# A change to a kernel

A Trainium2 kernel in Tile for eight cores. Each change is traced through the code before it is run; then its result is given, and at the end why.

## The inputs

From the reference program:

~~~python
D_MODEL = 1024
BATCH = 1
SEQ = 512
DEPTH = 2
N_META = 16
MLA_HEADS = 8
MLA_Q_RANK = 256
MLA_KV_RANK = 128
MLA_NOPE = 64
MLA_ROPE = 32
MLA_V = 64
ROPE_THETA = 10000.0
ATT_BLOCK = 128
DN_HEADS = 4
DN_DK = 128
DN_DV = 128
DN_CONV = 4
DN_CHUNK = 64
CV_CH = 512
CV_WIDTH = 31
D_FF = 2816
N_EXPERTS = 8
TOP_K = 2
D_FF_EXPERT = 1408
ALPHA = (2 * DEPTH) ** 0.25
BETA = (8 * DEPTH) ** -0.25
EPS = 1e-6
NEG_INF = -1e30
MLA_QK = MLA_NOPE + MLA_ROPE
DN_QKV = 2 * DN_HEADS * DN_DK + DN_HEADS * DN_DV
IN_SIZES = (MLA_Q_RANK, MLA_KV_RANK, MLA_ROPE, DN_QKV, DN_HEADS * DN_DV, DN_HEADS, DN_HEADS, CV_CH, CV_CH, D_MODEL, D_MODEL, D_MODEL)
IN_COLS = sum(IN_SIZES)
kernel_name = 'hybrid_gated_mla_deltanet_conformer_moe'
~~~

The reference program's inputs, by name, type and shape, before any split over the cores:

~~~text
x: bfloat16 [1, 512, 1024]
meta_tokens: bfloat16 [16, 1024]
w_in: bfloat16 [2, 1024, 6568]
mla_q_norm: bfloat16 [2, 256]
mla_w_uq: bfloat16 [2, 256, 768]
mla_kv_norm: bfloat16 [2, 128]
mla_w_ukv: bfloat16 [2, 128, 1024]
dn_conv_w: bfloat16 [2, 4, 1536]
dn_a_log: bfloat16 [2, 4]
dn_dt_bias: bfloat16 [2, 4]
dn_o_norm: bfloat16 [2, 128]
cv_dw_w: bfloat16 [2, 31, 512]
cv_dw_b: bfloat16 [2, 512]
cv_ln_g: bfloat16 [2, 512]
cv_ln_b: bfloat16 [2, 512]
w_br_mla: bfloat16 [2, 512, 1024]
w_br_dn: bfloat16 [2, 512, 1024]
w_br_cv: bfloat16 [2, 512, 1024]
w_mix_out: bfloat16 [2, 1024, 1024]
ln1_g: bfloat16 [2, 1024]
ln1_b: bfloat16 [2, 1024]
ln2_g: bfloat16 [2, 1024]
ln2_b: bfloat16 [2, 1024]
ffn_w_gate: bfloat16 [1, 1024, 2816]
ffn_w_up: bfloat16 [1, 1024, 2816]
ffn_w_down: bfloat16 [1, 2816, 1024]
moe_w_router: bfloat16 [1, 1024, 8]
moe_w_gate: bfloat16 [1, 8, 1024, 1408]
moe_w_up: bfloat16 [1, 8, 1024, 1408]
moe_w_down: bfloat16 [1, 8, 1408, 1024]
~~~

## The kernel

This version passes the check below. Parts that the changes do not touch are left out, as marked.

~~~python
import numpy as np
import ml_dtypes
import concourse.bass as bass
from concourse import mybir
BF = mybir.dt.bfloat16
HF = mybir.dt.float16
F32 = mybir.dt.float32
I32 = mybir.dt.int32
AF = mybir.ActivationFunctionType
OP = mybir.AluOpType
AX = mybir.AxisListType
G8 = [list(range(8))]
ALPHA = 4.0 ** 0.25
EPS = 1e-6
CORES = ("core_a", "core_b", "hbm")
O_Z, O_B, O_A, O_CA, O_CB, O_G = 1952, 2464, 2468, 2472, 2984, 3496
DBG = None
def input_shard_spec():
    return {
        "x": (None, CORES, None),
        "mla_w_uq": (None, None, CORES),
        "mla_w_ukv": (None, None, CORES),
        "ffn_w_gate": (None, None, CORES),
        "ffn_w_up": (None, None, CORES),
        "moe_w_gate": (None, CORES, None, None),
        "moe_w_up": (None, CORES, None, None),
        "moe_w_down": (None, CORES, None, None),
    }
def _consts():
# ... lines 30 to 38 left out
    id2 = np.concatenate([np.tile(np.eye(64), (2, 1)), np.zeros((128, 64))], 1)
# ... lines 40 to 61 left out
    valid = np.concatenate([valid, np.broadcast_to(valid[:, 0:1], (2, 32, 5))], 1)
    return dict(
        cb=cb.reshape(128, -1), cm=cm.reshape(128, -1), cf=cf.reshape(128, -1), mt=mt.astype(np.float32),
        cs=cs.reshape(8 * 80, 32).astype(np.float32), eye=eye.astype(np.float32),
# ... lines 66 to 68 left out
def kernel(tc, ins, outs):
    nc = tc.nc
    out = outs[0]
    V, S, P, T, Y = nc.vector, nc.scalar, nc.gpsimd, nc.tensor, nc.sync
    C = {k: nc.inline_tensor(v, name="c_" + k) for k, v in _consts().items()}
# ... lines 74 to 79 left out
    def drain(g):
        for _ in g:
            pass
    def zip_(*gs):
        gs = list(gs)
        while gs:
            for g in list(gs):
                try:
                    next(g)
                except StopIteration:
                    gs.remove(g)
            yield
    def merge(main, fill):
        for _ in main:
            next(fill, None)
            yield
    def delay(g, n):
        for _ in range(n):
            yield
        yield from g
    es = contextlib.ExitStack()
    with es:
        es.enter_context(tc.manual_schedule())
        cp = es.enter_context(tc.sbuf_pool(name="const", bufs=1))
        wp = es.enter_context(tc.sbuf_pool(name="wts", bufs=1))
        ap = es.enter_context(tc.sbuf_pool(name="act", bufs=1))
        pb = es.enter_context(tc.psum_pool(name="pb", bufs=2))
        ps = es.enter_context(tc.psum_pool(name="ps", bufs=1))
        pd = es.enter_context(tc.psum_pool(name="pd", bufs=3))
        def dn(dt=F32):
            return pd.tile([128, 512 if dt == F32 else 1024], dt, name="dn", tag="dn")
        def big():
            return pb.tile([128, 1024], F32, name="big", tag="big")
        def sm(dt=F32):
            return ps.tile([128, 512 if dt == F32 else 1024], dt, name="sm", tag="sm")
        def mm(o, l, r, st=True, sp=True):
            T.matmul(o, lhsT=l, rhs=r, start=st, stop=sp)
        def tap(name, a):
            if DBG == name:
                p, f = a.shape[0], a.free_size()
                P.dma_start(out=out[0, 0:p, 0:f], in_=a)
        x0 = ap.tile([80, 1024], BF, name="x0", tag="gR")
        Y.dma_start(out=x0[16:80, :], in_=ins["x"][0])
        Y.dma_start(out=x0[0:16, :], in_=ins["meta_tokens"][:, :])
        cm_ = cp.tile([128, 3, 128], BF, name="cm")
        S.dma_start(out=cm_[:], in_=C["cm"][:, :].rearrange("p (a b) -> p a b", a=3))
        identb, mneg, onesb = [cm_[:, i] for i in range(3)]
        cb = cp.tile([128, 9, 128], HF, name="cb")
        ident, ones, id2, sl, upi, b8, b32, b128, mean = [cb[:, i] for i in range(9)]
        cf = cp.tile([128, 4, 128], F32, name="cf")
        ut, msgn, onesf, idf = [cf[:, i] for i in range(4)]
        mt = cp.tile([128, 528], F32, name="mt")
        cst = cp.tile([80, 32], F32, name="cst")
        hot = cp.tile([128, 8], F32, name="hot")
        valid = cp.tile([128, 5], F32, name="valid")
        def load_consts():
            Y.dma_start(out=cb[:], in_=C["cb"][:, :].rearrange("p (a b) -> p a b", a=9))
            Y.dma_start(out=cst[:], in_=C["cs"][bass.ds(pid * 80, 80), :])
        def load_consts2():
            Y.dma_start(out=valid[:], in_=C["valid"][bass.ds(pid % 2 * 128, 128), :])
            Y.dma_start(out=cf[:], in_=C["cf"][:, :].rearrange("p (a b) -> p a b", a=4))
        def load_consts3():
            Y.dma_start(out=mt[:], in_=C["mt"][:, :])
            Y.dma_start(out=hot[:], in_=C["eye"][bass.ds(pid, 1), :].rearrange("o (p f) -> (o p) f", f=8))
        flight = []
        def wload(o, i):
            d = Y.dma_start(out=o, in_=i)
            if len(flight) >= 3:
                tc.add_manual_dep(d.ins, flight[-3].ins.name, mybir.DependencyInfo(mybir.DependencyClass.Sync, mybir.DependencyReason.DATA), reason="bounded prefetch")
            flight.append(d)
        def bc(a, n, ax):
            a = a.unsqueeze(ax)
            sh = list(a.shape)
            sh[ax] = n
            return a.to_broadcast(sh)
        def load_params():
            pr = ap.tile([128, 2, 128], BF, name="pr", tag="d_zg")
            prc = ap.tile([4, 2, 3, 128], BF, name="prc", tag="tb")
# ... lines 158 to 170 left out
            alog = cp.tile([128, 4], BF, name="alog")
            for i, n in enumerate(["dn_a_log", "dn_dt_bias"]):
                S.dma_start(out=alog[:, 2 * i:2 * i + 2], in_=ins[n][:, bass.ds(pact // 2, 1)].rearrange("a b -> (a b)").partition_broadcast(128))
            return pr, prc, alog
        ci = {nm: ap.tile([128, 292], HF, name="ci" + nm) for nm in "kqv"}
        hc = ap.tile([128, 560], HF, name="hc")
        hx = ap.tile([128, 8, 544], HF, name="hx")
        cgx = ap.tile([128, 8, 528], HF, name="cgx")
# ... lines 179 to 181 left out
        V.memset(hc[:, 540:560], 0.0)
        V.memset(hx[:, :, 0:16], 0.0)
        hres = ap.tile([128, 8, 80], F32, name="hres", tag="hres")
        hown = ap.tile([128, 8, 80], HF, name="hown", tag="hown")
        x0v = []
        for h in range(2):
            pt = dn(BF)
            for k in range(4):
                T.transpose(pt[:, k * 80:(k + 1) * 80], x0[:, (4 * h + k) * 128:(4 * h + k + 1) * 128], identb[0:80, 0:80])
            x0v.append(pt[:, 0:320].rearrange("p (k x) -> p k x", k=4))
            V.tensor_copy(hown[:, 4 * h:4 * h + 4, :], x0v[h])
        def res0():
            for h in range(2):
                V.tensor_copy(hres[:, 4 * h:4 * h + 4, :], x0v[h])
        def gather(o, i):
            with tc.collective(replica_groups=G8, shared_outs=[o], sems=1) as cc:
                (r,) = cc.sems
                n = cc.remote_dma_broadcast_einops(o, i, remote_sem=r, repeat="R p f -> S p R f")
                cc.wait_inc(r, n, acquire=[o])
        def gather_tok(own, gx, pad=0):
            n0 = own.shape[2] - 64
            xv = gx[:, :, pad + 16:pad + 528].rearrange("p k (r x) -> p k r x", r=8)
            with tc.collective(replica_groups=G8, shared_outs=[xv], sems=1) as cc:
                n = cc.remote_dma_broadcast_einops(xv, own[:, :, n0:n0 + 64], remote_sem=cc.sems[0], repeat="R p k x -> S p k R x")
                cc.wait_inc(cc.sems[0], n, acquire=[xv])
            if n0:
                V.tensor_copy(gx[:, :, pad:pad + 16], own[:, :, 0:16])
            return gx
        def load_params2():
            pr = cp.tile([128, 2, 128], BF, name="pr2")
            P.memset(pr[:], 0.0)
            for i, n in enumerate(["cv_ln_g", "cv_ln_b"]):
                for l in range(2):
                    Y.dma_start(out=pr[4 * i:4 * i + 4, l, :].rearrange("q (r p) -> q r p", r=8),
                                in_=ins[n][l].rearrange("(r q p) -> q r p", r=8, q=4))
            for i, n in enumerate(["ln1_g", "ln1_b", "ln2_g", "ln2_b"]):
                Y.dma_start(out=pr[8 + 8 * i:16 + 8 * i, :, :], in_=ins[n][:, :].rearrange("l (a b) -> a l b", a=8))
            return pr
        def prep_params(l, pr, prc, alog):
            pt = dn(BF)
            T.transpose(pt[:, 0:128], pr[:, l, :], identb)
            for g in range(3):
                T.transpose(pt[:, 128 + 4 * g:132 + 4 * g], prc[:, l, g, :], identb[0:4, 0:4])
            prt = cp.tile([128, 34], F32, name=f"prt{l}")
            V.tensor_copy(prt[:, 0:12], pt[:, 128:140])
            V.tensor_copy(prt[:, 12:34], pt[:, 12:34])
            negA = cp.tile([128, 2], F32, name=f"negA{l}")
            S.activation(negA[:, 0:1], alog[:, l:l + 1], AF.Exp)
            V.tensor_scalar(negA[:, 0:1], negA[:, 0:1], -1.0, None, op0=OP.mult)
            S.copy(negA[:, 1:2], alog[:, 2 + l:3 + l])
            return prt, negA
        def prep_taps(prt, negA):
            dg = {}
            wst = cp.tile([128, 16, 64], HF, name="wst")
            for nm, pc in (("k", 4), ("q", 0), ("v", 8)):
                dg[nm] = cp.tile([128, 4, 128], HF, name="dg" + nm)
            def fill():
                for eng, nm, pc in ((V, "k", 4), (P, "q", 0), (P, "v", 8)):
                    for j in range(4):
                        eng.tensor_scalar(dg[nm][:, j, :], ident, prt[:, pc + j:pc + j + 1], None, op0=OP.mult)
                    if nm != "q":
                        yield
                for m in range(16):
                    P.tensor_scalar(wst[:, m, :], id2[:, 0:64], prt[:, 12 + m:13 + m], 0.5, op0=OP.mult, op1=OP.mult)
            return prt, negA, dg, wst, fill()
        def load_mixer_weights(l):
            w = ins["w_in"][l]
            W = {}
            kp = "(k p) n -> p k n"
            W["a"] = wp.tile([128, 8, 416], BF, name="wa")
            W["ba"] = wp.tile([128, 8, 2], BF, name="wba")
            def la():
                if l == 0:
                    Y.dma_start(out=W["a"][:], in_=w[:, 0:416].rearrange(kp, p=128))
                    return
                for k in range(0, 8, 2):
                    wload(W["a"][:, k:k + 2], w[k * 128:(k + 2) * 128, 0:416].rearrange(kp, p=128))
            def lc(nm, off):
                W[nm] = wp.tile([128, 8, 128], BF, name="w" + nm)
                wload(W[nm][:], w[:, bass.ds(pid // 2 * 128 + off, 128)].rearrange(kp, p=128))
# ... lines 262 to 270 left out
            W["uq"] = wp.tile([128, 2, 128], BF, name="wuq")
# ... lines 272 to 275 left out
            W["ukv"] = wp.tile([128, 128], BF, name="wukv")
# ... lines 277 to 279 left out
            W["cv"] = wp.tile([128, 8, 128], BF, name="wcv")
            wload(W["cv"][:, :, 0:64], w[:, bass.ds(pid * 64 + O_CA, 64)].rearrange(kp, p=128))
            wload(W["cv"][:, :, 64:128], w[:, bass.ds(pid * 64 + O_CB, 64)].rearrange(kp, p=128))
            W["g"] = wp.tile([128, 8, 3, 128], BF, name="wg")
# ... lines 284 to 287 left out
        def load_tail_weights(l):
            W = {}
            for n in ["cv", "mla", "dn"]:
                W[n] = wp.tile([128, 4, 1024], BF, name="wbr_" + n, tag="wbr_" + n)
                src = ins["w_br_" + n][l].rearrange("(q p) n -> q p n" if n == "dn" else "(r q p) n -> q r p n", q=4, **({} if n == "dn" else {"r": 8}))
                for q in range(4):
                    wload(W[n][:, q, :], src[q])
            W["mix"] = wp.tile([128, 8, 1024], BF, name="wmix", tag="wmix")
            src = ins["w_mix_out"][l].rearrange("(k p) n -> p k n", p=128)
            for k in range(8):
                wload(W["mix"][:, k, :], src[:, k, :])
            return W
        def rsq(src, n, nm, scale, eps=EPS):
            p = src.shape[0]
            x, y, w, r = [ap.tile([p, n], F32, name=t + nm) for t in ("rx", "ry", "rw", "rr")]
# ... lines 303 to 310 left out
            V.scalar_tensor_tensor(y, r, -12.0, y, op0=OP.add, op1=OP.mult)
            return y
        def send(rx, src, pat, **kw):
            with tc.collective(replica_groups=G8, shared_outs=[rx[:]], sems=1) as cc:
                i_ = cc.remote_dma_broadcast_einops(rx[:], src, remote_sem=cc.sems[0], rearrange=pat, **kw)
                cc.wait_inc(cc.sems[0], i_, acquire=[rx[:]])
        TOK = "R (q p) S x -> S (R p) q x"
        def c_path(hown, W, PR):
            c = dn()
            for k in range(8):
                mm(c[0:80, 0:416], hown[:, k, :], W["a"][:, k, :], k == 0, k == 7)
            ca = ap.tile([80, 416], F32, name="ca", tag="tg", bufs=2)
            cn = ap.tile([80, 512], F32, name="cn", tag="gR")
            P.memset(cn[:, 384:448], 0.0)
            V.tensor_copy(ca[:], c[0:80, 0:416])
            ss = ap.tile([80, 2], F32, name="ss")
            jk = ap.tile([80, 256], F32, name="jk", tag="tg", bufs=2)
            V.scalar_tensor_tensor(jk[:], ca[:, 0:256], 1.0 / 256, ca[:, 0:256], op0=OP.mult, op1=OP.mult, accum_out=ss[:, 0:1])
            V.scalar_tensor_tensor(jk[:, 0:128], ca[:, 256:384], 1.0 / 128, ca[:, 256:384], op0=OP.mult, op1=OP.mult, accum_out=ss[:, 1:2])
            t1 = ap.tile([80, 4, 16], F32, name="ropet")
            k1, k2, co, si = ca[:, 384:400], ca[:, 400:416], cst[:, 0:16], cst[:, 16:32]
            P.tensor_tensor(t1[:, 0], k1, co, op=OP.mult)
            P.tensor_tensor(t1[:, 1], k2, si, op=OP.mult)
            P.tensor_tensor(t1[:, 2], k2, co, op=OP.mult)
            P.tensor_tensor(t1[:, 3], k1, si, op=OP.mult)
            for o in (448, 480):
                P.tensor_tensor(cn[:, o:o + 16], t1[:, 0], t1[:, 1], op=OP.subtract)
                P.tensor_tensor(cn[:, o + 16:o + 32], t1[:, 2], t1[:, 3], op=OP.add)
            rr = rsq(ss[:], 2, "c", 1.0)
            V.tensor_scalar(cn[:, 0:256], ca[:, 0:256], rr[:, 0:1], None, op0=OP.mult)
            V.tensor_scalar(cn[:, 256:384], ca[:, 256:384], rr[:, 1:2], None, op0=OP.mult)
            yield
            yield
            ct = dn()
            for i in range(4):
                T.transpose(ct[:, i * 80:(i + 1) * 80], cn[:, i * 128:(i + 1) * 128], idf[0:80, 0:80])
            cgo = ap.tile([128, 8, 80], HF, name="cgo", tag="mR")
            prt = PR[0]
            for i, pc in ((0, 30), (1, 31), (2, 29)):
                S.mul(cgo[:, i, :], ct[:, i * 80:(i + 1) * 80], prt[:, pc:pc + 1])
            S.copy(cgo[:, 3, :], ct[:, 240:320])
            for i, pc in ((0, 30), (1, 31), (2, 29)):
                V.scalar_tensor_tensor(cgo[:, 4 + i, :], ct[:, i * 80:(i + 1) * 80], prt[:, pc:pc + 1], cgo[:, i, :], op0=OP.mult, op1=OP.subtract)
            V.tensor_tensor(cgo[:, 7, :], ct[:, 240:320], cgo[:, 3, :], op=OP.subtract)
            gather_tok(cgo, cgx)
        def mixer(l, cpath, hx, W, WT, PR):
            prt, negA, dgs, wst, taps = PR
            nt, x0_ = (80, 16) if l == 0 else (64, 0)
            rx = {}
            for n in ("mla", "cv"):
                rx[n] = ap.tile([128, 4, nt], HF, name="rx_" + n)
            rx["dn"] = ap.tile([128, 8, nt], HF, name="rx_dn")
            rx["g"] = ap.tile([128, 8, 3, nt], HF, name="rx_g")
            st = {"l": l}
            n3 = 288
            def to_rm(fn, t, src):
                fn(t[:, :, x0_:x0_ + 64], src[:, 0:512].rearrange("p (r x) -> p r x", r=8))
                if l == 0:
                    fn(t[:, :, 0:16], bc(src[:, 512:528], 8, 1))
            def proj(p, w, meta=True):
                for k in range(8):
                    mm(p[:, 0:512], w(k), hx[:, k, 32:544], k == 0, k == 7)
                    if k in (2, 5):
                        yield
                if meta:
                    for k in range(8):
                        mm(p[:, 512:528], w(k), hx[:, k, 16:32], k == 0, k == 7)
                yield
            def conformer():
                p = big()
                yield from proj(p, lambda k: W["cv"][:, k, :])
                tb = ap.tile([64, 528], F32, name="tb", tag="tb")
# ... lines 383 to 397 left out
                cR = ap.tile([64, 8, nt], HF, name="cR", tag="cR")
# ... lines 399 to 402 left out
            def gates():
                gR = ap.tile([128, 3, 8, nt], HF, name="gR", tag="gR")
                pend = None
                def fin(b, p):
                    tg = ap.tile([128, 528], F32, name="tg", tag="tg", bufs=2)
                    m_ = 528 if l == 0 else 512
                    S.activation(tg[:, 0:m_], p[:, 0:m_], AF.Tanh, scale=0.5)
                    yield
                    to_rm(lambda o, i: V.tensor_scalar(o, i, 0.5, 0.5, op0=OP.mult, op1=OP.add), gR[:, b], tg)
# ... lines 412 to 416 left out
            def mla():
# ... lines 418 to 423 left out
                qk = wp.tile([128, 2, 528], F32, name="qk", tag="wa")
# ... lines 425 to 439 left out
                vt = ap.tile([128, 5, 64], HF, name="vt")
                S.copy(vt[:, 0:4], p[:, 0:256].rearrange("p (c x) -> p c x", c=4))
                S.copy(vt[0:16, 4], p[0:16, 256:320])
                mR = ap.tile([64, 8, nt], HF, name="mR", tag="mR")
                def chunk(i):
                    nq = 16 if i == 4 else 128
                    n = 0 if i == 4 else 128 * (i + 1)
                    q_ = qT[:, i * 128:i * 128 + nq]
                    p = big()
                    mm(p[0:nq, 496:512], q_, kT[:, 512:528], True, i != 4)
                    if i == 4:
                        mm(p[0:16, 496:512], identb[:, 0:16], mneg[:, 0:16], False, True)
                    else:
                        mm(p[:, 512:512 + n], q_, kT[:, 0:n], True, False)
                        mm(p[:, 512 + n - 128:512 + n], identb, mneg, False, True)
                    yield
                    st_ = ap.tile([128, 3], F32, name="st", bufs=2)
                    V.reduce_max(st_[0:nq, 0:1], p[0:nq, 496:512 + n], axis=AX.X, negate=True)
                    yield
                    pr = ap.tile([128, 528], HF, name="pr_", tag="pr_", bufs=2)
# ... lines 460 to 470 left out
                    pts = ap.tile([128, 640], HF, name="pts", tag="pts", bufs=2)
# ... lines 472 to 477 left out
                    for b in range(nb):
                        mm(o[0:64, 0:nq], vt[:, b, :], pts[:, b * 128:b * 128 + nq], False, b == nb - 1)
                    yield
                    if i == 4:
                        S.copy(mR[:, :, 0:16], bc(o[0:64, 0:16], 8, 1))
                    else:
                        S.copy(mR[:, 2 * i:2 * i + 2, x0_:x0_ + 64], o[0:64, 0:128].rearrange("p (r x) -> p r x", r=2))
                yield from zip_(chunk(3), delay(chunk(1), 1))
# ... lines 486 to 491 left out
            def c3(t, n=96):
                return t[:, 0:3 * n].rearrange("p (c x) -> p c x", c=3)
            def dt(nm, n=96, p=96):
                return ap.tile([p, 3, n], HF, name="d_" + nm, tag="d_" + {"UT": "P2", "TT": "P2T", "G": "sv", "QT": "P4T", "N32": "sv", "MT": "kbe", "w": "vb", "N96": "sq"}.get(nm, nm))
            def dproj(w):
                p = dn()
                for k in range(8):
                    mm(p[:, 0:n3], w[:, k, :], hx[:, k, bass.ds(hoff, n3)], k == 0, k == 7)
                return p
            def silu(p, nm):
                t = ap.tile([128, n3], F32, name="d_th", tag="d_th", bufs=2)
                S.activation(t[:], p[:, 0:n3], AF.Tanh, scale=0.5)
                s = ap.tile([128, n3], HF, name="d_s" + nm, tag="d_s" + nm)
                V.scalar_tensor_tensor(s[:], t[:], 1.0, p[:, 0:n3], op0=OP.add, op1=OP.mult)
                return s
            def split(r, n):
                h_, l_ = ap.tile([96, n], HF, name=f"d_rh{n}"), ap.tile([96, n], HF, name=f"d_rl{n}")
                V.tensor_copy(h_[:], r)
                V.tensor_tensor(l_[:], r, h_[:], op=OP.subtract)
                return h_, l_
            def spread(p, h_, l_, o):
                for cc in range(3):
                    for t, s_ in ((h_, True), (l_, False)):
                        mm(p[:, cc * 96:(cc + 1) * 96], t[:, o + cc:o + cc + 1].to_broadcast([96, 128]), ident[0:96, 0:96], s_, not s_)
            m0, m1 = valid[:, 3:4], valid[:, 4:5]
            def zgate():
                p = dproj(W["z"])
                yield
                sz = silu(p, "z")
                zg = ap.tile([128, 3, n3], HF, name="d_zg", tag="d_zg")
                for i, m_ in ((0, m0), (1, m1)):
                    V.tensor_scalar(zg[:, i, :], sz[:], prt[:, 32:33], m_, op0=OP.mult, op1=OP.mult)
                st["zg"] = zg
                yield
            def dn_front():
                ba = dn()
                for cc in range(3):
                    for k in range(8):
                        mm(ba[0:96, 2 * cc:2 * cc + 2], hx[:, k, bass.ds(hoff + 96 * cc, 96)], W["ba"][:, k, :], k == 0, k == 7)
                bas = ap.tile([96, 3, 2], F32, name="d_bas")
                V.tensor_copy(bas[:], ba[0:96, 0:6].rearrange("p (c t) -> p c t", c=3))
                p = dproj(W["k"])
                vl = valid[0:96, 0:3]
                d1 = ap.tile([96, 8, 3], F32, name="d_1")
                beta, sp, g, gc, egc, be, kds, nb_ = [d1[:, i, :] for i in range(8)]
                st["d1"] = d1
                V.tensor_scalar(g, bas[:, :, 1], negA[0:96, 1:2], None, op0=OP.add)
                V.scalar_tensor_tensor(sp, g, -1.0, g, op0=OP.mult, op1=OP.max)
# ... lines 540 to 550 left out
                def conv(nm):
                    p = dn()
                    for j in range(4):
                        mm(p[:, 0:n3], dgs[nm][:, j, :], ci[nm][:, 1 + j:1 + j + n3], j == 0, j == 3)
                    return p
                sk = silu(conv("k"), "k")
                sqk = ap.tile([128, n3], BF, name="d_qk", tag="d_N")
# ... lines 558 to 562 left out
                sqq = ap.tile([128, n3], BF, name="d_qq", tag="d_qq")
# ... lines 564 to 571 left out
                R = dn()
# ... lines 573 to 575 left out
                ssn = ap.tile([96, 6], F32, name="d_ssn")
# ... lines 577 to 579 left out
                rh_, rl_ = split(rn, 6)
                st["rhl"] = rh_, rl_
                V.tensor_copy(gc, pg[0:96, 0:3])
                cd = ap.tile([128, 3], F32, name="d_cd")
                V.tensor_tensor(kds, pg[0:96, 8:11], gc, op=OP.subtract)
                S.activation(cd[:], pg[:, 8:11], AF.Exp)
                EG = ap.tile([128, n3], HF, name="d_EG")
# ... lines 587 to 589 left out
                D = ap.tile([96, 3, 96], F32, name="d_D", tag="d_D")
# ... lines 591 to 594 left out
                V.tensor_scalar(nb_, beta, -1.0, None, op0=OP.mult)
                st.update(sk=sk, sq=sq, pv=pv, cd=cd, EG=EG, D=D)
                yield
            def dn_core():
                d1, cd, EG, gm, sk, sq = [st[k] for k in ("d1", "cd", "EG", "D", "sk", "sq")]
                beta, sp, g, gc, egc, be, kds, nb_ = [d1[:, i, :] for i in range(8)]
                ident96 = ident[0:96, 0:96]
                sv = silu(st["pv"], "v")
                kn = ap.tile([128, n3], HF, name="d_kn")
                qn = ap.tile([128, n3], HF, name="d_qn")
                p = dn()
                spread(p, *st["rhl"], 0)
                p2 = dn()
                spread(p2, *st["rhl"], 3)
                V.tensor_tensor(kn[:], sk[:], p[:, 0:n3], op=OP.mult)
                yield
                k3, q3 = c3(kn), c3(qn)
                def prod(pairs, m=96, n=96):
                    p = dn()
                    for cc in range(3):
                        for i, (a, b) in enumerate(pairs):
                            mm(p[0:m, cc * n:(cc + 1) * n], a if a is ident96 else a[:, cc, :], b[:, cc, :], i == 0, i == len(pairs) - 1)
                    return c3(p[0:m, :], n)
                def ev(p, nm, eng, n=96, m=96):
                    t = dt(nm, n, m)
                    S.copy(t[:], p) if eng is S else V.tensor_copy(t[:], p)
                    return t
                def msk(a, m, nm):
                    t = dt(nm)
                    V.tensor_tensor(t[:], a, bc(m[0:96, 0:96], 3, 1), op=OP.mult)
                    return t
                gml = ap.tile([96, 3, 96], F32, name="d_gml", tag="d_gml")
                for cc in range(3):
                    V.scalar_tensor_tensor(gml[:, cc, :], gm[:, cc, :], nb_[:, cc:cc + 1], sl[0:96, 0:96], op0=OP.mult, op1=OP.mult)
                N = dt("N")
# ... lines 630 to 634 left out
                E = msk(N[:], b8, "E")
                ET = msk(c3(pt[0:96, :]), b8, "ET")
                X, XT = dt("X"), dt("XT")
# ... lines 638 to 643 left out
                gmu = ap.tile([96, 3, 96], HF, name="d_gmu")
                V.tensor_tensor(gmu[:], gm[:], bc(upi[0:96, 0:96], 3, 1), op=OP.mult)
                qkT = dt("qkT")
                V.tensor_tensor(qkT[:], pq, gmu[:], op=OP.mult)
                Z = ev(prod([(ident96, X), (P2T, X)]), "Z", S)
                ZT = ev(prod([(ident96, XT), (P2, XT)]), "ZT", V)
# ... lines 650 to 652 left out
                for cc in range(3):
                    T.transpose(pt[0:96, cc * 128:(cc + 1) * 128], sv[:, cc * 96:(cc + 1) * 96], ident)
                vb = dt("vb", 128)
                for cc in range(3):
                    V.tensor_scalar(vb[:, cc, :], pt[0:96, cc * 128:(cc + 1) * 128], beta[:, cc:cc + 1], 0.5, op0=OP.mult, op1=OP.mult)
                N32 = msk(N[:], b32, "N32")
                X = ev(prod([(ident96, Z), (P4T, Z)]), "X", S)
                XT = ev(prod([(ident96, ZT), (Z, P4T)]), "XT", V)
                yield
                E, ET = ev(prod([(XT, N32)]), "E", S), ev(prod([(N32, XT)]), "ET", V)
# ... lines 663 to 665 left out
                yield
                kbe, kd = dt("kbe", 128), dt("kd", 128)
                V.tensor_tensor(kbe[:], c3(pt[0:96, :], 128), bc(be, 128, 2), op=OP.mult)
                V.tensor_tensor(kd[:], c3(pt[0:96, :], 128), bc(kds, 128, 2), op=OP.mult)
                Z = ev(prod([(ident96, X), (ET, X)]), "Z", S)
                ZT = ev(prod([(ident96, XT), (X, ET)]), "ZT", V)
# ... lines 672 to 674 left out
                X = ev(prod([(ident96, Z), (E2T, Z)]), "X", S)
                XT = ev(prod([(ident96, ZT), (Z, E2T)]), "XT", V)
                yield
                E, ET = ev(prod([(XT, N96)]), "E", S), ev(prod([(N96, XT)]), "ET", V)
                yield
                qd = ap.tile([128, n3], HF, name="d_qd")
                V.tensor_tensor(qd[:], qn[:], EG[:], op=OP.mult)
                UT = ev(prod([(ident96, ET), (E, ET)]), "UT", V)
                yield
                XT = ev(prod([(ident96, XT), (X, UT)]), "TT", V)
# ... lines 685 to 691 left out
                MT = dt("MT", 128, 128)
                p = prod([(w, kd)], 128, 128)
                Sb = ap.tile([128, 128], HF, name="d_Sb", bufs=2)
# ... lines 695 to 697 left out
                QT = dt("QT", 96, 128)
                V.tensor_tensor(QT[:], c3(qd), prod([(w, qkT)], 128, 96), op=OP.subtract)
                yield
                po = sm()
                mm(po[:, 0:96], ub[:, 0, :], qkT[:, 0, :], True, False)
                for cc in (1, 2):
                    sp_ = dn()
                    mm(sp_[:, 0:128], kd[:, cc, :], ub[:, cc, :], True, False)
                    mm(sp_[:, 0:128], MT[:, cc, :], Sb[:], False, True)
                    mm(po[:, cc * 96:(cc + 1) * 96], Sb[:], QT[:, cc, :], False, False)
                    mm(po[:, cc * 96:(cc + 1) * 96], ub[:, cc, :], qkT[:, cc, :], False, False)
                    Sb = ap.tile([128, 128], HF, name="d_Sb", bufs=2)
                    S.copy(Sb[:], sp_[:, 0:128])
                    yield
                Sg = ap.tile([128, 8, 128], HF, name="d_Sg", tag="tg", bufs=2)
# ... lines 713 to 718 left out
                M01 = ap.tile([128, 2, 128], HF, name="d_M01")
                S.copy(M01[:], pt[:, 0:256].rearrange("p (c x) -> p c x", c=2))
                Gt = dt("G", 96, 128)
                V.tensor_scalar(Gt[:, 0, :], QT[:, 0, :], m1, None, op0=OP.mult)
                yield
                p = dn()
                mm(p[:, 0:96], M01[:, 1, :], QT[:, 2, :])
                G2 = ap.tile([128, 96], HF, name="d_G2")
# ... lines 727 to 731 left out
                V.tensor_scalar(Gt[:, 1:3, :], p[:, 0:192].rearrange("p (c x) -> p c x", c=2), m1, None, op0=OP.mult)
                st.update(po=po, Gt=Gt, Sg=Sg)
                for _ in range(8):
                    yield
            def dn_out():
                po, Gt, Sg, zg = [st[k] for k in ("po", "Gt", "Sg", "zg")]
                for cc in range(3):
                    mm(po[:, cc * 96:(cc + 1) * 96], Sg[:, bass.ds(pair, 1), :].rearrange("p a b -> p (a b)"), Gt[:, cc, :], False, cc == 2)
                osq = ap.tile([128, n3], BF, name="d_osq", tag="d_qq")
                S.activation(osq[:], po[:, 0:n3], AF.Square)
                of = ap.tile([128, 2, n3], F32, name="d_of", tag="tb")
# ... lines 743 to 750 left out
                dR = ap.tile([128, 8, nt], HF, name="dR", tag="d_gml")
# ... lines 752 to 755 left out
                    V.tensor_tensor(dR[:, :, 0:16], bc(of[:, 0, 16:32], 8, 1), bc(p[:, 16:32], 8, 1), op=OP.mult)
                    tap("dn", dR[:].rearrange("p r x -> p (r x)"))
                send(rx["dn"], dR[:], "R p S x -> S p R x")
            drain(zip_(cpath, islice(taps, 1), dn_front()))
            drain(taps)
            fill = chain(zgate(), conformer(), gates(), mla(), tail_pre(rx, nt, WT, prt, st))
            drain(merge(dn_core(), fill))
            dn_out()
            drain(fill)
            return rx, nt, st
        def ln_fm(xr, nt, gcol, bcol, prt):
            p = sm()
            for k in range(8):
                mm(p[:, 0:nt], mean, xr[:, k, :], k == 0, k == 7)
            xc = ap.tile([128, 8, nt], F32, name="lnxc", tag="tb")
            sq = ap.tile([128, 8, nt], BF, name="lnsq", tag="pts", bufs=2)
            p2 = dn()
            for h in range(2):
                hs = slice(4 * h, 4 * h + 4)
                V.tensor_tensor(xc[:, hs, :], xr[:, hs, :], bc(p[:, 0:nt], 4, 1), op=OP.subtract)
                S.activation(sq[:, hs, :], xc[:, hs, :], AF.Square)
                for k in range(4 * h, 4 * h + 4):
                    mm(p2[:, 0:nt], onesb, sq[:, k, :], k == 0, k == 7)
            for k in range(8):
                S.mul(xc[:, k, :], xc[:, k, :], prt[:, gcol + k:gcol + k + 1])
            rs = rsq(p2[:, 0:nt], nt, "ln", 1.0 / 1024)
            ho = ap.tile([128, 8, nt], HF, name="hown", tag="hown")
            for h in range(2):
                hs = slice(4 * h, 4 * h + 4)
                V.tensor_tensor(xc[:, hs, :], xc[:, hs, :], bc(rs, 4, 1), op=OP.mult)
                if h:
                    V.tensor_tensor(ho[:, hs, :], xc[:, hs, :], bc(prt[:, bcol + 4:bcol + 8], nt, 2), op=OP.add)
                else:
                    for k in range(4):
                        S.activation(ho[:, k, :], xc[:, k, :], AF.Identity, bias=prt[:, bcol + k:bcol + k + 1])
            def residual():
                hr = ap.tile([128, 8, nt], F32, name="hres", tag="hres")
                V.tensor_tensor(hr[:], xc[:], bc(prt[:, bcol:bcol + 8], nt, 2), op=OP.add)
                return hr
            return ho, residual
        def m8(p, nt):
            return p[:].rearrange("p (m x) -> p m x", m=8)[:, :, 0:nt]
        def branch(rx, nt, W, b, n, src, big_):
            for m in range(8):
                for q in range(4):
                    mm(big_[:, m * 128:m * 128 + nt], W[n][:, q, m * 128:(m + 1) * 128], src[:, q, :], q == 0, q == 3)
                if m % 3 == 2:
                    yield
            yield
        def gated(rx, nt, b, p):
            t = ap.tile([128, 8, nt], F32, name=f"mg{b}", tag="tb" if b == 2 else "tg", bufs=1 if b == 2 else 2)
            V.tensor_tensor(t[:], m8(p, nt), rx["g"][:, :, b, :], op=OP.mult)
            return t
        def tail_pre(rx, nt, W, prt_, st):
            if st["l"] == 0:
                pt = dn(BF)
                for l in range(2):
                    T.transpose(pt[:, l * 128:(l + 1) * 128], LP2[:, l, :], identb)
                V.tensor_copy(PRL[:], pt[:, 0:256].rearrange("p (l x) -> p l x", l=2)[:, :, 0:40])
            prt = PRL[:, st["l"]]
            cvt = rx["cv"]
            p = dn()
            for q in range(4):
                mm(p[:, 0:nt], ones, cvt[:, q, :], q == 0, q == 3)
            mu = ap.tile([128, 80], F32, name="lnmu")
            S.mul(mu[:, 0:nt], p[:, 0:nt], 1.0 / 512)
            xc = ap.tile([128, 4, nt], F32, name="cvxc", tag="pr_", bufs=2)
            yield
            V.tensor_tensor(xc[:], cvt[:], bc(mu[:, 0:nt], 4, 1), op=OP.subtract)
            sq = ap.tile([128, 4, nt], BF, name="cvsq", tag="pts", bufs=2)
# ... lines 826 to 834 left out
            th = ap.tile([128, 4, nt], F32, name="cvth", tag="pr_", bufs=2)
            S.activation(th[:], xc[:], AF.Tanh, scale=0.5)
            V.tensor_scalar(th[:], th[:], 0.5, 0.5, op0=OP.mult, op1=OP.add)
            cvy = ap.tile([128, 4, nt], HF, name="cvy")
            V.tensor_tensor(cvy[:], th[:], xc[:], op=OP.mult)
            yield
            p = big()
            yield from branch(rx, nt, W, 0, "mla", rx["mla"], p)
            m0 = gated(rx, nt, 0, p)
            p = big()
            yield from branch(rx, nt, W, 2, "cv", cvy, p)
            m2 = gated(rx, nt, 2, p)
            V.tensor_tensor(m0[:], m0[:], m2[:], op=OP.add)
            st["m0"] = m0
        def tail_post(rx, nt, hres, W, st):
            dy = ap.tile([128, 4, nt], HF, name="dy", tag="cvy")
            dv = rx["dn"][:].rearrange("p (h s) x -> p h s x", s=2)
            V.tensor_tensor(dy[:], dv[:, :, 0, :], dv[:, :, 1, :], op=OP.add)
            p = big()
            drain(branch(rx, nt, W, 1, "dn", dy, p))
            m1 = gated(rx, nt, 1, p)
            mb = ap.tile([128, 8, nt], HF, name="mb", tag="pts", bufs=2)
            V.tensor_tensor(mb[:], st["m0"][:], m1[:], op=OP.add)
            p = big()
            for m in range(8):
                for k in range(8):
                    mm(p[:, m * 128:m * 128 + nt], W["mix"][:, k, m * 128:(m + 1) * 128], mb[:, k, :], k == 0, k == 7)
            xr = ap.tile([128, 8, nt], HF, name="xr", tag="gR")
            V.scalar_tensor_tensor(xr[:], hres, ALPHA, m8(p, nt), op0=OP.mult, op1=OP.add)
            return ln_fm(xr[:], nt, 8, 16, PRL[:, st["l"]])
        g = load_mixer_weights(0)
        W = next(g)
        load_consts()
        LP = load_params()
        gather_tok(hown, hx, 16)
        PR0 = []
        cp0 = c_path(hown, W, PR0)
        res0()
        next(cp0)
        PRA = [prep_params(l, *LP) for l in range(2)]
        PR0 += prep_taps(*PRA[0])
        next(PR0[4])
        next(g)
        LP2 = load_params2()
        WT = load_tail_weights(0)
        wgu = wp.tile([128, 2, 8, 352], BF, name="wgu", tag="wgu")
        for i, n in enumerate(["ffn_w_gate", "ffn_w_up"]):
            wload(wgu[:, i], ins[n][0].rearrange("(k p) n -> p k n", p=128))
        wdn = wp.tile([128, 22, 1024], BF, name="wdn", tag="wdn")
        src = ins["ffn_w_down"][0].rearrange("(r q p) n -> q r p n", r=8, q=22)
        for q in range(22):
            wload(wdn[:, q, :], src[q])
        PRL = cp.tile([128, 2, 40], F32, name="prl")
        rx, nt, st = mixer(0, cp0, hx, W, WT, PR0)
        hown, res = tail_post(rx, nt, hres[:], WT, st)
        gather_tok(hown, hx, 16)
        hres = res()
        tap("h1", hres[:].rearrange("p k x -> p (k x)"))
        rh = ap.tile([128, 22, 80], HF, name="rh", tag="gR")
        for t in range(3):
            f = 128 if t < 2 else 96
            nq = f // 16
            p, pm = big(), dn()
            for i in range(2):
                for k in range(8):
                    mm(p[0:f, i * 512:(i + 1) * 512], wgu[:, i, k, t * 128:t * 128 + f], hx[:, k, 32:544], k == 0, k == 7)
                for k in range(8):
                    mm(pm[0:f, i * 16:i * 16 + 16], wgu[:, i, k, t * 128:t * 128 + f], hx[:, k, 16:32], k == 0, k == 7)
            sg = ap.tile([128, 528], HF, name="sg", tag="cR")
            S.activation(sg[0:f, 0:512], p[0:f, 0:512], AF.Silu)
            S.activation(sg[0:f, 512:528], pm[0:f, 0:16], AF.Silu)
            hd = ap.tile([128, 8, 80], HF, name=f"hid{t}", tag="mR" if t == 2 else "pts", bufs=1 if t == 2 else 2)
            V.tensor_tensor(hd[0:f, :, 16:80], sg[0:f, 0:512].rearrange("p (r x) -> p r x", r=8), p[0:f, 512:1024].rearrange("p (r x) -> p r x", r=8), op=OP.mult)
            V.tensor_tensor(hd[0:f, :, 0:16], bc(sg[0:f, 512:528], 8, 1), bc(pm[0:f, 16:32], 8, 1), op=OP.mult)
            d = rh[:, 8 * t:8 * t + nq, :]
            with tc.collective(replica_groups=G8, shared_outs=[d], sems=1) as cc:
                i_ = cc.remote_dma_broadcast_einops(d, hd[0:f], remote_sem=cc.sems[0], rearrange=TOK, sizes={"p": 16})
                cc.wait_inc(cc.sems[0], i_, acquire=[d])
        PR1 = prep_taps(*PRA[1])
        drain(PR1[4])
        p = big()
        for q in range(22):
            for m in range(8):
                mm(p[:, m * 128:m * 128 + 80], wdn[:, q, m * 128:(m + 1) * 128], rh[:, q, :], q == 0 and m % 4 == 0, q == 21 and m % 4 == 3)
        xr = ap.tile([128, 8, 80], HF, name="xr", tag="gR")
        V.scalar_tensor_tensor(xr[:], hres[:], ALPHA, m8(p, 80), op0=OP.mult, op1=OP.add)
        hown, res = ln_fm(xr[:], 80, 24, 32, PRL[:, 0])
        gather_tok(hown, hx, 16)
        hres = res()
        tap("h2", hres[:].rearrange("p k x -> p (k x)"))
        W = list(load_mixer_weights(1))[-1]
        WT = load_tail_weights(1)
        wr = wp.tile([128, 8, 8], BF, name="wr")
        wload(wr[:], ins["moe_w_router"][0].rearrange("(k p) e -> p k e", p=128))
        wmg = wp.tile([128, 2, 8, 1408], BF, name="wmg", tag="wdn")
        for i, n in enumerate(["moe_w_gate", "moe_w_up"]):
            src = ins[n][0, 0].rearrange("(k p) n -> p k n", p=128)
            for k in range(8):
                wload(wmg[:, i, k], src[:, k])
        rx, nt, st = mixer(1, c_path(hown, W, PR1), hx, W, WT, PR1)
        hown, res = tail_post(rx, nt, hres[:, :, 16:80], WT, st)
        pl = dn()
        for k in range(8):
            mm(pl[0:64, 0:8], hown[:, k, :], wr[:, k, :], k == 0, k == 7)
        pt = dn(HF)
        for k in range(8):
            T.transpose(pt[0:64, k * 128:(k + 1) * 128], hown[:, k, :], ident)
        r1 = ap.tile([64, 4], F32, name="rt")
        lg, l2, e1 = [ap.tile([64, 8], F32, name="lg" + n) for n in "abc"]
        gd = ap.tile([64, 8], HF, name="gd")
        V.tensor_copy(lg[:], pl[0:64, 0:8])
        xg = ap.tile([64, 1024], HF, name="xg", tag="tg", bufs=2)
        S.copy(xg[:, 0:512], pt[0:64, 0:512])
        V.tensor_copy(xg[:, 512:1024], pt[0:64, 512:1024])
# ... lines 949 to 953 left out
        V.reduce_max(r1[:, 1:2], lg[:], axis=AX.X)
        S.activation(r1[:, 2:3], r1[:, 1:2], AF.Exp)
        V.tensor_scalar(l2[:], l2[:], r1[:, 1:2], None, op0=OP.is_ge)
        V.tensor_scalar(r1[:, 2:3], r1[:, 2:3], 1.0, None, op0=OP.add)
        V.reciprocal(r1[:, 3:4], r1[:, 2:3])
        V.scalar_tensor_tensor(gd[:], e1[:], r1[:, 3:4], l2[:], op0=OP.mult, op1=OP.mult)
        hxf = hx[:].rearrange("p k x -> p (k x)")
        xt = hxf[:, 0:4096].rearrange("p (q f) -> p q f", q=4)
        gx = ap.tile([128, 4, 8], HF, name="gx")
        with tc.collective(replica_groups=G8, shared_outs=[xt, gx[:]], sems=2) as cc:
            i1 = cc.remote_dma_broadcast_einops(xt, xg[:], remote_sem=cc.sems[0], repeat="R (q p) f -> S (R p) q f", sizes={"p": 16})
            i2 = cc.remote_dma_broadcast_einops(gx[:], gd[:], remote_sem=cc.sems[1], repeat="R (q p) f -> S (R p) q f", sizes={"p": 16})
            cc.wait_inc(cc.sems[0], i1, acquire=[xt])
            cc.wait_inc(cc.sems[1], i2, acquire=[gx[:]])
        hres = res()
        io = ap.tile([128, 528], HF, name="io", tag="d_D")
        Y.dma_start(out=io[:], in_=C["io"][:, :])
        wmd = []
        src = ins["moe_w_down"][0, 0].rearrange("(k p) n -> p k n", p=128)
        for k, n in ((0, "mla"), (4, "dn"), (8, "cv")):
            t = wp.tile([128, 4, 1024], BF, name=f"wmd{k}", tag="wbr_" + n)
            for k2 in range(k, min(k + 4, 11)):
                wload(t[:, k2 - k], src[:, k2])
                wmd.append(t[:, k2 - k])
        gbt = []
        for n, t in (("ln2_g", "wq"), ("ln2_b", "wv")):
            gbt.append(wp.tile([64, 1024], BF, name="bc_" + n, tag=t))
            wload(gbt[-1][:], ins[n][1].partition_broadcast(64))
        gs = ap.tile([128, 4, 8], F32, name="gs")
        ge, se, cn_, ps_ = [ap.tile([128, 4], F32, name="g" + n) for n in "escp"]
        sh = ap.tile([128, 9], HF, name="gsh")
# ... lines 985 to 990 left out
        p = dn()
        mm(p[:, 0:4], upi, sh[:, 0:4], True, False)
        mm(p[:, 0:4], ones, sh[:, 4:8], False, False)
        mm(p[:, 4:5], ones, sh[:, 8:9], False, True)
        V.tensor_tensor(ps_[:], p[:, 0:4], sh[:, 0:4], op=OP.mult)
        cnt = ap.tile([1, 1], I32, name="cnt")
        V.tensor_copy(cnt[:], p[0:1, 4:5])
        mo = wp.tile([128, 4800], HF, name="mo", tag="wgu")
        mt_ = wp.tile([128, 2816], HF, name="mt_", tag="wa")
        xs_ = wp.tile([128, 2560], HF, name="xs", tag="wg")
        yy = [wp.tile([128, 1024], HF, name=f"yy{c}", tag=t) for c, t in enumerate(("wz", "wcv", "wk"))]
        yr = wp.tile([128, 2, 8, 512], HF, name="yr", tag="wmix")
        yp, ry = yr[:, 0], yr[:, 1].rearrange("p r (m x) -> p r m x", m=8)
        def moe_pass(s0, n, first):
            cs = [(c, min(128, n - c)) for c in range(0, n, 128)]
            hm = mo[:, 0:11 * n].rearrange("p (t x) -> p t x", t=11)
            sel = mo[:, 11 * n:15 * n].rearrange("p (q x) -> p q x", q=4)
            selT = mt_[:, 0:512 * len(cs)].rearrange("p (c x) -> p c x", c=len(cs))
            selw = mt_[:, 1536:1536 + 4 * n].rearrange("p (q x) -> p q x", q=4)
            xs = xs_[:, 0:8 * n].rearrange("p (k x) -> p k x", k=8)
            for q in range(4):
                V.tensor_scalar(sel[:, q, :], io[:, s0:s0 + n], ps_[:, q:q + 1], None, op0=OP.is_equal)
            for q in range(4):
                P.tensor_scalar(selw[:, q, :], sel[:, q, :], ge[:, q:q + 1], None, op0=OP.mult)
            kb = 2 if n <= 256 else 1
            for e in range(8 // kb):
                p = dn()
                for j in range(kb):
                    k = e * kb + j
                    for q in range(4):
                        mm(p[:, j * 256:j * 256 + n], xt[:, q, k * 128:(k + 1) * 128], sel[:, q, :], q == 0, q == 3)
                pv = p[:, 0:512].rearrange("p (j x) -> p j x", j=kb)[:, :, 0:n]
                (S.copy if e % 2 else V.tensor_copy)(xs[:, e * kb:(e + 1) * kb, :], pv)
            for t in range(11):
                p = dn()
                gp, up = (p[:, 0:n], p[:, 256:256 + n]) if n <= 256 else (p[:, 0:n], dn()[:, 0:n])
                for i, o in enumerate((gp, up)):
                    for k in range(8):
                        mm(o, wmg[:, i, k, t * 128:(t + 1) * 128], xs[:, k, :], k == 0, k == 7)
                sg = ap.tile([128, n], F32, name="sgm", tag="tg", bufs=2)
                S.activation(sg[:], gp, AF.Silu)
                V.tensor_tensor(hm[:, t, :], sg[:], up, op=OP.mult)
                if t == 3:
                    for c, (c0, nc_) in enumerate(cs):
                        pt = sm(HF)
                        for q in range(4):
                            T.transpose(pt[0:nc_, q * 128:(q + 1) * 128], selw[:, q, c0:c0 + nc_], ident)
                        V.tensor_copy(selT[0:nc_, c, :].rearrange("s (r q x) -> s q r x", r=8, q=4),
                                      pt[0:nc_, 0:512].rearrange("s (q r x) -> s q r x", q=4, r=8))
            for c, (c0, nc_) in enumerate(cs):
                for h in range(2):
                    p = dn()
                    for t in range(11):
                        mm(p[0:nc_, :], hm[:, t, c0:c0 + nc_], wmd[t][:, h * 512:(h + 1) * 512], t == 0, t == 10)
                    (S.copy if h else V.tensor_copy)(yy[c][0:nc_, h * 512:(h + 1) * 512], p[0:nc_, :])
            for m in range(8):
                p = dn()
                for c, (c0, nc_) in enumerate(cs):
                    mm(p[:], yy[c][0:nc_, m * 128:(m + 1) * 128], selT[0:nc_, c, :], c == 0, c == len(cs) - 1)
                if not first:
                    V.tensor_tensor(yp[:, m, :], p[:], yp[:, m, :], op=OP.add)
                else:
                    (V.tensor_copy if m % 2 else S.copy)(yp[:, m, :], p[:])
        moe_pass(0, 192, True)
        idA = ap.tile([128, 128], F32, name="idA", tag="d_vb")
        V.tensor_scalar(idA[:], idf, ALPHA, None, op0=OP.mult)
        pf = big()
        for k in range(8):
            mm(pf[0:64, k * 128:(k + 1) * 128], hres[:, k, :], idA[:], k % 4 == 0, False)
        with tc.If(nc.values_load(cnt[0:1, 0:1], min_val=0, max_val=512) > 192):
            moe_pass(192, 320, False)
        with tc.collective(replica_groups=G8, shared_outs=[ry], sems=4) as cc:
            for j in range(4):
                d = ry[:, :, 2 * j:2 * j + 2, :]
                i_ = cc.remote_dma_broadcast_einops(d, yp[:, 2 * j:2 * j + 2, :].rearrange("p m (s x) -> p m s x", s=8),
                                                    remote_sem=cc.sems[j], rearrange="R p m S x -> S p R m x")
                cc.wait_inc(cc.sems[j], i_, acquire=[d])
        for m in range(8):
            for r in range(8):
                mm(pf[0:64, m * 128:(m + 1) * 128], ry[:, r, m, :], ident, False, m % 4 == 3 and r == 7)
        bs = ap.tile([64, 2, 6], F32, name="bs")
        mv = ap.tile([64, 2], F32, name="mv")
        for h in range(2):
            V.bn_stats(bs[:, h, :], pf[0:64, h * 512:(h + 1) * 512])
        V.bn_aggr(mv[:], bs[:])
        xn = hxf[0:64, 0:2048].bitcast(F32)
        yo = ap.tile([64, 1024], BF, name="yo", tag="gR")
        yg = wp.tile([64, 2, 8, 512], BF, name="yg", tag="wdn")
# ... lines 1079 to 1087 left out
        if DBG is None:
            for h in range(2):
                for r in range(0, 8, 2):
                    (S if r % 4 else Y).dma_start(out=out[0, r * 64:(r + 2) * 64, h * 512:(h + 1) * 512].rearrange("(r p) f -> p r f", r=2), in_=yg[:, h, r:r + 2, :])
~~~

## The check

Each version is built for the chip and then run in the instruction-level simulator with its race detector on. The run must end, and the outputs must be finite and agree with the reference within bounds. A version can fail by a data race, a semaphore race, a deadlock, NaN or inf, wrong values, a read of memory that it has not written, or a refusal by the build. The simulator fills memory that was never written with NaN and refuses most reads of bytes that still belong to an earlier tile. Tile gives a tile its slot at its first write; tiles of one tag take their slots in the order in which the code first writes them, while other ready work may be reordered; a deadlock over slots is found when the kernel is built.

## Change 1, to the kernel above

~~~diff
--- before.py
+++ after.py
@@ -111,9 +111,13 @@
         def big():
             return pb.tile([128, 1024], F32, name="big", tag="big")
         def sm(dt=F32):
-            return ps.tile([128, 512 if dt == F32 else 1024], dt, name="sm", tag="sm")
+            return ps.tile([128, 384 if dt == F32 else 768], dt, name="sm", tag="sm")
+        wm = ps.tile([128, 128], F32, name="wm")
         def mm(o, l, r, st=True, sp=True):
             T.matmul(o, lhsT=l, rhs=r, start=st, stop=sp)
+        def warm(n):
+            for _ in range(n):
+                mm(wm[:], identb, identb, False, False)
         def tap(name, a):
             if DBG == name:
                 p, f = a.shape[0], a.free_size()
@@ -767,6 +771,7 @@
             p = sm()
             for k in range(8):
                 mm(p[:, 0:nt], mean, xr[:, k, :], k == 0, k == 7)
+            warm(6)
             xc = ap.tile([128, 8, nt], F32, name="lnxc", tag="tb")
             sq = ap.tile([128, 8, nt], BF, name="lnsq", tag="pts", bufs=2)
             p2 = dn()
@@ -852,6 +857,7 @@
             V.tensor_tensor(dy[:], dv[:, :, 0, :], dv[:, :, 1, :], op=OP.add)
             p = big()
             drain(branch(rx, nt, W, 1, "dn", dy, p))
+            warm(14)
             m1 = gated(rx, nt, 1, p)
             mb = ap.tile([128, 8, nt], HF, name="mb", tag="pts", bufs=2)
             V.tensor_tensor(mb[:], st["m0"][:], m1[:], op=OP.add)
@@ -859,6 +865,7 @@
             for m in range(8):
                 for k in range(8):
                     mm(p[:, m * 128:m * 128 + nt], W["mix"][:, k, m * 128:(m + 1) * 128], mb[:, k, :], k == 0, k == 7)
+            warm(8)
             xr = ap.tile([128, 8, nt], HF, name="xr", tag="gR")
             V.scalar_tensor_tensor(xr[:], hres, ALPHA, m8(p, nt), op0=OP.mult, op1=OP.add)
             return ln_fm(xr[:], nt, 8, 16, PRL[:, st["l"]])
@@ -870,7 +877,9 @@
         PR0 = []
         cp0 = c_path(hown, W, PR0)
         res0()
+        warm(18)
         next(cp0)
+        warm(12)
         PRA = [prep_params(l, *LP) for l in range(2)]
         PR0 += prep_taps(*PRA[0])
         next(PR0[4])
@@ -887,6 +896,7 @@
         PRL = cp.tile([128, 2, 40], F32, name="prl")
         rx, nt, st = mixer(0, cp0, hx, W, WT, PR0)
         hown, res = tail_post(rx, nt, hres[:], WT, st)
+        warm(52)
         gather_tok(hown, hx, 16)
         hres = res()
         tap("h1", hres[:].rearrange("p k x -> p (k x)"))
@@ -919,6 +929,7 @@
         xr = ap.tile([128, 8, 80], HF, name="xr", tag="gR")
         V.scalar_tensor_tensor(xr[:], hres[:], ALPHA, m8(p, 80), op0=OP.mult, op1=OP.add)
         hown, res = ln_fm(xr[:], 80, 24, 32, PRL[:, 0])
+        warm(28)
         gather_tok(hown, hx, 16)
         hres = res()
         tap("h2", hres[:].rearrange("p k x -> p (k x)"))
@@ -931,7 +942,10 @@
             src = ins[n][0, 0].rearrange("(k p) n -> p k n", p=128)
             for k in range(8):
                 wload(wmg[:, i, k], src[:, k])
-        rx, nt, st = mixer(1, c_path(hown, W, PR1), hx, W, WT, PR1)
+        cp1 = c_path(hown, W, PR1)
+        next(cp1)
+        warm(20)
+        rx, nt, st = mixer(1, cp1, hx, W, WT, PR1)
         hown, res = tail_post(rx, nt, hres[:, :, 16:80], WT, st)
         pl = dn()
         for k in range(8):
@@ -965,6 +979,7 @@
             i2 = cc.remote_dma_broadcast_einops(gx[:], gd[:], remote_sem=cc.sems[1], repeat="R (q p) f -> S (R p) q f", sizes={"p": 16})
             cc.wait_inc(cc.sems[0], i1, acquire=[xt])
             cc.wait_inc(cc.sems[1], i2, acquire=[gx[:]])
+        warm(50)
         hres = res()
         io = ap.tile([128, 528], HF, name="io", tag="d_D")
         Y.dma_start(out=io[:], in_=C["io"][:, :])
@@ -1059,6 +1074,7 @@
             mm(pf[0:64, k * 128:(k + 1) * 128], hres[:, k, :], idA[:], k % 4 == 0, False)
         with tc.If(nc.values_load(cnt[0:1, 0:1], min_val=0, max_val=512) > 192):
             moe_pass(192, 320, False)
+        warm(12)
         with tc.collective(replica_groups=G8, shared_outs=[ry], sems=4) as cc:
             for j in range(4):
                 d = ry[:, :, 2 * j:2 * j + 2, :]
~~~

### Trace

1. The hunks in order.
 - `sm()` shrinks from 512 F32 / 1024 narrow columns to 384 / 768. A new tile `wm` [128,128] F32 joins pool `ps` (bufs=1). `warm(n)` issues n matmuls `mm(wm[:], identb, identb, False, False)`.
 - `ln_fm`: `warm(6)` after the mean matmuls into `sm()`.
 - `tail_post`: `warm(14)` after the dn branch, `warm(8)` after the mix matmuls.
 - Prologue: `warm(18)` before `next(cp0)`, `warm(12)` after it.
 - `warm(52)` before the h1 gather, `warm(28)` before the h2 gather.
 - `cp1` is now made and advanced once before `mixer(1, ...)`, with `warm(20)` between.
 - `warm(50)` after the xg/gx collective, `warm(12)` after the `If`.

2. Operand check. `identb` is `cm_[:, 0]`, BF, 128×128, filled by `S.dma_start(out=cm_[:], ...)` before every `warm`. Both operands are bf16 in SBUF from partition 0. The output is 128 F32 columns in PSUM, 512 bytes, well inside one bank. TensorE may write it, and the operands are legal.

3. Who uses a column of `sm` beyond 384? `ln_fm` uses `p[:, 0:nt]`, at most 80. `po` uses `cc * 96` up to 288. In `moe_pass`, `sm(HF)` is written to column 512 of 768 and read as `pt[0:nc_, 0:512]`. The printed users fit. Some bodies are left out (`mla`, `tail_pre`, `dn_core` in part), so a hidden `sm` user cannot be checked.

4. PSUM space, in bytes per partition. `pb`: 2 × 4096 = 8192. `pd`: 3 × 2048 = 6144. `ps` before: 2048. The sum is 16384, which is all eight banks. After the change, `ps` holds 384 × 4 = 1536 for `sm` and 128 × 4 = 512 for `wm`, again 2048. In bytes the total is still exactly 16384.

5. Does padding break that sum? If each PSUM tile slot is rounded up to a bank, `ps` becomes 4096 and the total 18432, over the limit, and the build would refuse. If only the pool is rounded, 1536 + 512 is one bank exactly and fits. The printed code sizes every PSUM tile by hand to whole banks (`512 if dt == F32 else 1024`), and this change picks 384 + 128 = 512. Both point to slots taken by declared bytes, but no line proves it. This stays open as the largest risk.

6. If `sm` and `wm` share a bank, do accumulation bits suffer? The Trainium skill's PSUM page states that a first matmul clears the bits of the whole bank in the quadrants written, and that a matmul without it sets bits only on its own columns. `warm` passes `False` for start, so it clears nothing. The long group `po` opens with `mm(po[:, 0:96], ub[:, 0, :], qkT[:, 0, :], True, False)` and continues without start. A `warm` would touch only the `wm` columns, so `po` keeps its partial sums. Had `warm` used start=True, an open group could have lost its sums.

7. The reverse direction: an `sm` start clears the `wm` bits, so the next `warm` overwrites `wm` with the identity instead of adding. Nothing reads `wm`, so either value is harmless to the outputs.

8. Could the first `warm(18)` add onto NaN? `wm` was never written then. Where the bit is clear, the write overwrites with identity values. Where it is set, the add takes whatever lies there. The simulator follows the bits, and bytes that no matmul has written have no reason to be marked, so overwrite is the expected case.

9. Is there a PE write beside a VectorE read in one bank? In `ln_fm`, `warm(6)` stands between the mean matmuls and `V.tensor_tensor(xc[:, hs, :], xr[:, hs, :], bc(p[:, 0:nt], 4, 1), ...)`. On PE's queue the warm matmuls follow the mean matmuls. The vector read waits for the mean matmuls, and six warm writes may still be running. In a shared bank the Trainium skill's PSUM page calls that a collision even at disjoint columns. Tile keeps dependencies at bank granularity and generates all the waits, which would put the read and the warm writes in sequence. The described tracker speaks of one tensor, however, so two tiles in one bank are not plainly covered. This is the second open risk. Elsewhere (`warm(14)`, `warm(8)`, `warm(50)`) the neighbouring vector and scalar reads are of `big` or `dn` tiles in other banks.

10. `next(cp1)` before the mixer. The first half takes `c = dn()`, `ca` and `jk` (tag `tg`, two bufs) and `cn` (tag `gR`). The previous `gR` holder is `xr` of layer 0, read by `ln_fm` and finished by dependency. `cn` itself is last read by the transposes in the second half, and `gates` takes `gR` only in `fill`, after `drain(zip_(cpath, ...))`. First writes keep their order, so no slot cycle arises.

11. Rounds in the `zip_` for layer 1: the generator stands at the first `yield`. Round one reaches the second `yield`, and round two runs `ct`, `cgo` and `gather_tok(cgo, cgx)`, one round earlier than before. `cgo` needs `PR[0]`; `PR1` was filled and `drain(PR1[4])` ran long before. Layer 0 already used the same one-step advance with `cp0`. The `pd` slot of `c` is released after the copy into `ca`. Collectives keep their order: h2 gather, then the `cgo` gather.

12. Other PE neighbours. `warm(12)` stands after the `If` and before the collective, while the `pf` group is open in a `big` slot. `pf` lies in `pb` banks, so its bits are untouched. `warm(50)` follows `cc.wait_inc`, outside the collective block, and touches no semaphore of it. No removed line carried a wait.

13. Forecast. Values, slots, generator order and accumulation bits all hold. The riskiest new access is the `wm` write beside the `sm` read in `ln_fm`. The per-tile padding reading, which would need a ninth bank, is the strongest rival, ahead of a bank conflict. The byte sum of exactly 2048 in `ps` and the hand-sized tiles tilt the balance slightly towards a pass, with low confidence.

Verdict before the run: it passes the check (chance of passing: 52 in 100).

### Result

The version was refused by the build.

~~~text
ValueError: Not enough space for pool "pd" with 6 kb per partition, max_allocated=0 in MemoryType.PSUM. There was 2 banks left
Pool allocated at kernel.py:124
~~~

## Trying a fix

Step 5 names it: each PSUM slot takes a whole bank. `pb` has four, `sm` and the new `wm` one each, so `pd`, needing three (6 kb), finds the reported 2 left. Warm-ups must reuse `sm`'s slot, or its live tile in `ln_fm`, without accumulating onto stale bytes.

~~~diff
--- before.py
+++ after.py
@@ -112,11 +112,11 @@
             return pb.tile([128, 1024], F32, name="big", tag="big")
         def sm(dt=F32):
-            return ps.tile([128, 384 if dt == F32 else 768], dt, name="sm", tag="sm")
-        wm = ps.tile([128, 128], F32, name="wm")
+            return ps.tile([128, 512 if dt == F32 else 1024], dt, name="sm", tag="sm")
         def mm(o, l, r, st=True, sp=True):
             T.matmul(o, lhsT=l, rhs=r, start=st, stop=sp)
-        def warm(n):
+        def warm(n, t=None):
+            t = sm() if t is None else t
             for _ in range(n):
-                mm(wm[:], identb, identb, False, False)
+                mm(t[:, 384:512], identb, identb)
         def tap(name, a):
             if DBG == name:
@@ -772,5 +772,5 @@
             for k in range(8):
                 mm(p[:, 0:nt], mean, xr[:, k, :], k == 0, k == 7)
-            warm(6)
+            warm(6, p)
             xc = ap.tile([128, 8, nt], F32, name="lnxc", tag="tb")
             sq = ap.tile([128, 8, nt], BF, name="lnsq", tag="pts", bufs=2)
~~~

The pools need 4 + 1 + 3 = 8 banks again. In `ln_fm` the warm-ups write columns 384 to 511 of `p` after its group has ended; same-bank tracking orders the vector reads behind them. Every other printed call site has no live `sm` tile, so one slot suffices. Starting each matmul avoids reading old bytes, and no group is open in that bank. The remaining risks are a left-out `sm` user and the early `next(cp1)`, whose order matches layer 0. Chance of passing: 85 in 100.

The patched version passed the check.

The run confirms that the pools fit and that the patched version, which was not run on a chip, passes the check. It does not test the two hunks apart. The patch cures the fault and keeps every `warm` call. It gives up the separate tile: in `ln_fm` the reads of `p` now wait for `warm(6, p)`. "Warm-ups must reuse `sm`'s slot" is too strong, since another tag's slot also keeps eight banks.

## Why change 1 failed

The deciding rule, an allocator rule that the message's count confirms, is that each PSUM slot is padded to a whole bank, so part-bank sizes save nothing. Before the change one tag, `sm`, with `bufs=1` kept `ps` at one bank, and the three pools used exactly the eight that exist. The second name `wm` opened a second slot.

On a chip. The build refuses this version, so no program exists and nothing reaches a chip.

The trace in hindsight. Step 5 raised the right question and gave the figure 18432, but it then said that the hand-sized tiles "point to slots taken by declared bytes", and whole-bank sizes fit padding just as well. Step 13 repeated that weighing and wrongly listed slots among the things that hold. The open point was decidable: two tags (by default the tiles' names) in one PSUM pool mean two slots, and two live tiles never share a bank.

Steps 6, 7 and 9 weighed a shared bank, which this version would not have had. The collision feared in step 9 therefore did not exist here. The patched version does put the warm matmuls of `ln_fm` in the bank that is being read, but inside one tile, `p`, whose same-bank accesses by two engines are ordered.

Step 8 called overwriting the expected case. The Trainium skill's PSUM page says that the first kernel of a fresh process finds every written-bit set, so there the first warm matmul would add; no printed line shows how the simulator's bits start. In the patched version `mm(t[:, 384:512], identb, identb)` starts each time with the bits cleared, at points where no group is open in that bank.

To carry over. When a change adds a tag (by default the tile's name) or a buffer to a PSUM pool, count whole banks per slot over all pools, since two part-bank tiles do not combine into one. Slices of one tile can share a bank.
